# A change to a kernel

A Trainium2 kernel in Tile. Each change is traced through the code before it is run; then its result is given, and at the end why.

## The inputs

From the reference program:

~~~python
D_MODEL = 1024
BATCH = 1
SEQ = 256
DEPTH = 1
HEAD_DIM = 64
Q_BLOCK = 128
A_HEADS = 4
IDX_HEADS = 4
IDX_DIM = 32
DSA_TOPK = 256
B_HEADS = 4
N_NSA_KV = 6
CMP_BLOCK = 32
CMP_STRIDE = 16
CMP_HIDDEN = 256
SLC_BLOCK = 64
SLC_TOPN = 16
WINDOW = 512
FORCE_SCORE = 1e9
C_HEADS = 4
C_VDIM = 2 * HEAD_DIM
N_BUCKETS = 32
MAX_DISTANCE = 128
N_BIAS_HEADS = A_HEADS + B_HEADS + C_HEADS
N_EXPERTS = 32
TOP_K = 4
D_FF = D_MODEL
SWIGLU_LIMIT = 7.0
SWIGLU_ALPHA = 1.702
DN_ALPHA = (2 * DEPTH) ** 0.25
DN_BETA = (8 * DEPTH) ** -0.25
LN_EPS = 1e-5
A_W = A_HEADS * HEAD_DIM
B_W = B_HEADS * HEAD_DIM
C_W = C_HEADS * C_VDIM
IN_SIZES = (A_HEADS * HEAD_DIM, HEAD_DIM, HEAD_DIM,
            IDX_HEADS * IDX_DIM, IDX_DIM, IDX_HEADS,
            B_HEADS * HEAD_DIM, N_NSA_KV * HEAD_DIM, 3 * B_HEADS,
            C_HEADS * 2 * HEAD_DIM, C_HEADS * 2 * HEAD_DIM, C_W,
            3 * D_MODEL)
D_IN = sum(IN_SIZES)
kernel_name = "hybrid_dsa_nsa_diff_moe_deepnorm_adaln"
def setup_inputs(seed: int = 0) -> dict:
    key = jax.random.key(seed)
    ks = jax.random.split(key, 32)
    L, D = DEPTH, D_MODEL
    cmp_in = CMP_BLOCK * HEAD_DIM
    return {
        "x": _normal(ks[0], (BATCH, SEQ, D), 1.0),
        "c": _normal(ks[1], (BATCH, D), 1.0),
        "rel_bias": _normal(ks[2], (N_BUCKETS, N_BIAS_HEADS), 0.5),
        "mod_attn_w": _normal(ks[3], (L, D, 3 * D), 0.1 * D ** -0.5),
        "mod_attn_b": _normal(ks[4], (L, 3 * D), 0.02),
        "w_in": _normal(ks[5], (L, D, D_IN), D ** -0.5),
        "cmp_pos": _normal(ks[6], (L, 2, CMP_BLOCK, HEAD_DIM), 0.1),
        "cmp_w1": _normal(ks[7], (L, 2, cmp_in, CMP_HIDDEN), cmp_in ** -0.5),
        "cmp_w2": _normal(ks[8], (L, 2, CMP_HIDDEN, HEAD_DIM), CMP_HIDDEN ** -0.5),
        "diff_lambda": _normal(ks[9], (L, 4, HEAD_DIM), 0.1),
        "diff_norm_g": 1.0 + _normal(ks[10], (L, C_VDIM), 0.02),
        "w_branch_a": _normal(ks[11], (L, A_W, D), A_W ** -0.5),
        "w_branch_b": _normal(ks[12], (L, B_W, D), B_W ** -0.5),
        "w_branch_c": _normal(ks[13], (L, C_W, D), C_W ** -0.5),
        "w_out": _normal(ks[14], (L, D, D), DN_BETA * D ** -0.5),
        "ln1_g": 1.0 + _normal(ks[15], (L, D), 0.02),
        "ln1_b": _normal(ks[16], (L, D), 0.02),
        "mod_ffn_w": _normal(ks[17], (L, D, 3 * D), 0.1 * D ** -0.5),
        "mod_ffn_b": _normal(ks[18], (L, 3 * D), 0.02),
        "router_w": _normal(ks[19], (L, D, N_EXPERTS), D ** -0.5),
        "router_b": _normal(ks[20], (L, N_EXPERTS), 0.01),
        "exp_w_gu": _normal(ks[21], (L, N_EXPERTS, D, 2 * D_FF), D ** -0.5),
        "exp_b_gu": _normal(ks[22], (L, N_EXPERTS, 2 * D_FF), 0.02),
        "exp_w_down": _normal(ks[23], (L, N_EXPERTS, D_FF, D), DN_BETA * D_FF ** -0.5),
        "exp_b_down": _normal(ks[24], (L, N_EXPERTS, D), 0.02),
        "ln2_g": 1.0 + _normal(ks[25], (L, D), 0.02),
        "ln2_b": _normal(ks[26], (L, D), 0.02),
    }
def setup_inputs(seed=0):
    import zlib
    import numpy as np
    out = dict(_drawn_inputs(seed))
    spreads = {}
    factors = {'cmp_pos': 3.288,
     'diff_lambda': 5.356,
     'diff_norm_g': 6.158,
     'router_b': 4.155,
     'exp_b_gu': 8.0,
     'exp_b_down': 6.38,
     'ln2_g': 2.801,
     'ln2_b': 2.803}
    for name, (base, spread) in spreads.items():
        noise = np.random.default_rng([zlib.crc32(name.encode()), seed]).standard_normal(out[name].shape)
        drawn = base * np.exp(spread * noise) if base else spread * noise
        out[name] = __import__('jax').numpy.asarray(drawn.astype(out[name].dtype))
    for name, factor in factors.items():
        out[name] = (out[name] * factor).astype(out[name].dtype)
    return out
~~~

## The kernel

This version passes the check below. Parts that the changes do not touch are left out, as marked.

~~~python
import math
from contextlib import ExitStack
import numpy as np
import concourse.bass as bass
import concourse.tile as tile
from concourse import mybir
F32 = mybir.dt.float32
F32R = mybir.dt.float32r
I32 = mybir.dt.int32
AF = mybir.ActivationFunctionType
OP = mybir.AluOpType
AX = mybir.AxisListType
S = 256
D = 1024
NE = 32
LAM_INIT = 0.2
ALPHA = 2.0 ** 0.25
EPS = 1e-5
NEG = -1e30
TAKEN = -3e38
BIG = 1000.0
CAP = 128
HALF = 64
RAW_BUFS = 5
AHEAD = 4
CONSTS = {}
def _constants():
    p = np.arange(128)[:, None]
    j = np.arange(128)[None, :]
    parts = [
        ("ident", (p == j)),
        ("upper", (p < j)),
        ("ones", np.ones((128, 128))),
        ("fold", (p % 64 == np.arange(64)[None, :])),
        ("fold16", (p % 16 == np.arange(16)[None, :])),
        ("iota", np.where(j < CAP, j - BIG, 0.0) + 0 * p),
        ("iota_hi", j + CAP - BIG + 0 * p),
        ("iota_dup", j % 64 - BIG + 0 * p),
        ("diag", np.where(j <= p, 0.0, NEG)),
        ("cmp0", np.where(16 * np.arange(32)[None, :] + 31 <= p, 0.0, NEG)),
        ("cmp1", np.where((16 * np.arange(32)[None, :] + 31 <= p + 128) & (np.arange(32)[None, :] < 15), 0.0, NEG)),
        ("iota32", np.arange(32)[None, :] + 0 * p),
        ("key", 31 - np.arange(32)[None, :] + np.where(np.arange(32)[None, :] == 0, 1e6, 0) + 0 * p),
        ("id32", (p % 32 == np.arange(32)[None, :])),
        ("row", p),
    ]
    at, arrays = 0, []
    for name, a in parts:
        a = np.asarray(a, np.float32)
        CONSTS[name] = (at, a.shape[1])
        at += a.shape[1]
        arrays.append(a)
    return np.ascontiguousarray(np.concatenate(arrays, 1))
def _buckets():
    v = np.arange(384)
    d = 255 - v
    n = np.maximum(d, 0)
    nf = np.maximum(n, 1).astype(np.float32)
    large = 16 + (np.log(nf / np.float32(16)) / np.float32(math.log(8.0)) * np.float32(16)).astype(np.int32)
    b = np.where(n < 16, n, np.minimum(large, 31))
    one = np.zeros((33, 384), np.float32)
    one[b[d >= 0], v[d >= 0]] = 1.0
    one[32, d < 0] = NEG
    return one
class Stream:
# ... lines 66 to 78 stand in the diff
        self.at[key] = len(self.todo)
        self.todo.append((key, get, n))
    def high(self, last):
        while self.highs <= min(last, 2 * len(self.todo) - 1):
            half = self.highs
            u, s = divmod(half, 2)
            key, get, n = self.todo[u]
            if s == 0:
                self.cur = self.raw(get(), n)
            m = n // 2
            src = self.cur[:, s * m:(s + 1) * m]
            hi = self.tile("hi", half)
            self.nc.scalar.activation(hi[:, :m], src, AF.Copy)
            self.parts[half] = [src, hi, None, m]
            self.highs += 1
    def low(self, last):
        while self.lows <= min(last, self.highs - 1):
            part = self.parts[self.lows]
            src, hi, _, m = part
            part[2] = self.tile("lo", self.lows)
            self.nc.vector.tensor_sub(part[2][:, :m], src, hi[:, :m].bitcast(F32))
            self.lows += 1
    def ensure(self, half):
        while self.lows <= min(half, 2 * len(self.todo) - 1):
            self.high(self.lows)
            self.low(self.lows)
    def use(self, key, s):
        h = 2 * self.at[key] + s
        if self.extra is None:
            self.ensure(h + self.ahead)
        _, hi, lo, m = self.parts.pop(h)
        return lambda a, w: (hi[:, a:a + w], lo[:, a:a + w])
def body(tc, A, taps=None):
    nc = tc.nc
    ctx = ExitStack()
    V, ACT, PE, POOL = nc.vector, nc.scalar, nc.tensor, nc.gpsimd
    with ctx:
        wp = ctx.enter_context(tc.tile_pool(name="w", bufs=1))
        cp = ctx.enter_context(tc.tile_pool(name="const", bufs=1))
        psp = ctx.enter_context(tc.tile_pool(name="ps", bufs=8, space=bass.MemoryType.PSUM))
        dp = ctx.enter_context(tc.tile_pool(name="dram", bufs=1, space=bass.MemoryType.DRAM))
        ctx.enter_context(tc.manual_schedule(engines={mybir.EngineType.PE, mybir.EngineType.SP, mybir.EngineType.Pool}))
        W = Stream(nc, wp, 3)
        def ps():
            return psp.tile([128, 512], F32, tag="b", name="b")
        def mm(out, x, w, start, stop, **kw):
            PE.matmul(out, x, w, start=start, stop=stop, skip_group_check=True, **kw)
        def mm3(out, w, xh, xl, start, stop):
            mm(out, w[0], xh, start, False)
            mm(out, w[1], xh, False, False)
            mm(out, w[0], xl, False, stop)
        def mm3b(out, xh, xl, w, start, stop):
            mm(out, xh, w[0], start, False)
            mm(out, xh, w[1], False, False)
            mm(out, xl, w[0], False, stop)
        cst = cp.tile([128, A["cst"].shape[1]], F32, name="cst")
        def C(name, rows=128):
            at, n = CONSTS[name]
            return cst[:rows, at:at + n]
        eps = cp.tile([128, 1], F32, name="eps")
        V.memset(eps, EPS)
        scol = cp.tile([128, 8], F32, name="scol")
        pp = cp.tile([128, 2, 64], F32, name="pp")
        cnt = cp.tile([128, 32], F32, name="cnt")
        def s8(shape, name, dt=F32):
            return cp.tile(shape, dt, tag="s8", name=name, bufs=6)
# ... lines 145 to 147 left out
        with p1:
            q = p1.enter_context(tc.tile_pool(name="p1", bufs=1))
            def s4(name, shape=(128, D)):
                return q.tile(list(shape), F32, tag="s4", name=name, bufs=8)
# ... lines 152 to 160 left out
            POOL.dma_start(out=mb, in_=A["moda_b"])
            crow = s4("crow")
            nc.sync.dma_start(out=crow, in_=A["crow"].partition_broadcast(128))
            xT = s8([128, 8, S], "xT")
            moda = {0: W.raw(A["moda"][0])}
            nc.sync.dma_start(out=xT[:, 0:2], in_=A["xT"][:, 0:2])
            wg1 = {0: W.raw(A["wg1"][0], 1504)}
            srow = s4("srow")
# ... lines 169 to 178 left out
            POOL.memset(tab, 1.0)
            def small_loads():
                nc.sync.dma_start(out=ccol, in_=A["ccol"])
                nc.sync.dma_start(out=cst, in_=A["cst"])
                nc.sync.dma_start(out=tab[0:32], in_=A["rel"])
                nc.sync.dma_start(out=onehot, in_=A["onehot"])
                nc.sync.dma_start(out=pos, in_=A["cpos"])
                for dup in range(2):
                    nc.sync.dma_start(out=w2[:, :, :, dup], in_=A["cw2"])
                nc.sync.dma_start(out=dl, in_=A["dlam"].partition_broadcast(128))
                nc.sync.dma_start(out=gC, in_=A["dnorm"].partition_broadcast(128))
                nc.sync.dma_start(out=rw, in_=A["rw"])
                nc.sync.dma_start(out=rb, in_=A["rb"].partition_broadcast(128))
# ... lines 192 to 194 left out
            hh = s8([128, 8, S], "hh", F32R)
            hl = s8([128, 8, S], "hl", F32R)
            g1 = [ps() for _ in range(7)]
            g1w = {}
            def g1_prepare(k):
                r = moda.pop(k) if k in moda else W.raw(A["moda"][k])
                w = wg1.pop(k) if k in wg1 else W.raw(A["wg1"][k], 1504)
                if k in (2, 4, 6):
                    nc.sync.dma_start(out=xT[:, k:k + 2], in_=A["xT"][:, k:k + 2])
                if k == 7:
                    small_loads()
                junk = s4("junk")
# ... lines 207 to 213 left out
                ACT.activation(hh[:, k], ht, AF.Copy)
                V.tensor_sub(hl[:, k], ht, hh[:, k].bitcast(F32))
                for half, pieces in enumerate((
# ... lines 217 to 221 left out
                )):
                    hi, lo = W.tile("hi"), W.tile("lo")
                    def view(t, a, b, how):
                        if how is None:
                            return t[:, a:b]
                        return t[:, a:b].rearrange(how, e=src.shape[-1], c=src.shape[1])
                    for a, b, src, how in pieces:
                        ACT.activation(view(hi, a, b, how), src, AF.Copy)
                    for a, b, src, how in pieces:
                        V.tensor_sub(view(lo, a, b, how), src, view(hi.bitcast(F32), a, b, how))
                    g1w[k, half] = (hi, lo)
            def g1_multiply(k):
                for half in range(2):
                    hi, lo = g1w.pop((k, half))
                    for n in range(7):
                        blk = 7 * half + n
# ... lines 238 to 248 left out
            W.add("u0", lambda: A["wu0"], 1664)
            for u in range(4):
                W.add(("c", u), lambda u=u: A["wck"][u] if u < 2 else A["wcv"][u - 2])
                W.add(("cmp", u), lambda u=u: A["cw1"][u // 2, u % 2])
            for u in range(12):
                W.add(("mg", u), lambda u=u: A["wmg"][u])
            for name, u in (("br", 0), ("br", 1), ("out", 0), ("br", 2), ("out", 1), ("br", 3), ("out", 2), ("out", 3)):
                W.add((name, u), lambda name=name, u=u: A["w" + name][u])
            W.ensure(2)
            qT = s8([128, 8, S], "qT")
            kT = s4("kT", (128, 3, S))
# ... lines 260 to 264 left out
            ACT.activation(ix[:, 0], g1[0][:, 0:256], AF.Copy)
            V.tensor_copy(ix[:, 1], g1[5][:, 0:256])
            ACT.activation(qT[:, 0], g1[0][:, 256:512], AF.Copy, scale=0.125)
            V.tensor_copy(kT[:, 0], g1[5][:, 256:512])
            V.tensor_scalar(qT[:, 7], g1[4][:, 0:256], 0.125, None, op0=OP.mult)
            ACT.activation(kvt[0:64, 0, 0:255], g1[4][0:64, 257:512], AF.Copy)
            ACT.activation(kvt[64:128, 1], g1[4][64:128, 256:512], AF.Copy)
            V.tensor_copy(kv[0:64, 0], g1[4][0:64, 256:512])
            V.tensor_copy(kv[64:128, 1, 0:255], g1[4][64:128, 257:512])
            POOL.dma_start(out=kv[64:128, 0, 0:255], in_=kvt[0:64, 0, 0:255])
            POOL.dma_start(out=kv[0:64, 1], in_=kvt[64:128, 1])
            ACT.activation(qT[:, 1:3], bank(1), AF.Copy, scale=0.125)
            V.tensor_copy(kT[:, 1:3], bank(6))
            ACT.activation(qT[:, 3:5], bank(2), AF.Copy, scale=0.125)
            ACT.activation(qT[:, 5:7], bank(3), AF.Copy, scale=0.125)
            vpad = s4("vpad", (128, 2, 448))
            POOL.memset(vpad, 0.0)
# ... lines 282 to 284 left out
            for s in range(2):
                w = W.use("u0", s)
# ... lines 287 to 297 left out
            POOL.dma_start(out=bd, in_=brow)
            POOL.dma_start(out=skew, in_=bd[:, None, :].to_broadcast([12, 128, 384]))
            src = skew[:]
            def bias_tile(f):
                t = s4("bias", (128, 4, 256))
                POOL.dma_start(out=t, in_=bass.AP(tensor=src.tensor, offset=src.offset + 127 + f * 4 * 128 * 384,
                                                  ap=[[383, 128], [128 * 384, 4], [1, 256]]))
                return t
            for i in range(2):
                ACT.activation(vpad[:, i, 0:384].rearrange("p (c e) -> p c e", c=3)[:, :, 64:128],
                               bb[i][:, 0:192].rearrange("p (c e) -> p c e", c=3), AF.Copy)
# ... lines 309 to 331 left out
            def take(rounds):
                for _ in range(rounds):
# ... lines 334 to 338 left out
            for j in range(2):
# ... lines 340 to 344 left out
                ACT.activation(bs[:, :, 0], blk, AF.Copy)
# ... lines 346 to 348 left out
            def compress(u):
                j, kh = divmod(u, 2)
                for s in range(2):
                    w = W.use(("cmp", u), s)
# ... lines 353 to 357 left out
            ckT = s4("ckT", (128, 4, S))
            bk = [ps(), ps()]
            cv = s4("cv", (128, 2, 512))
            for u in range(2):
                for s in range(2):
                    w = W.use(("c", u), s)
# ... lines 364 to 374 left out
            for u in range(2):
                for s in range(2):
                    w = W.use(("c", 2 + u), s)
                    if u == 0:
                        ACT.activation(ckT[:, 2 * s:2 * s + 2], bk[s].rearrange("p (a t) -> p a t", a=2), AF.Copy)
# ... lines 380 to 386 left out
            for i in range(2):
                ACT.activation(cv[:, i], bb[i], AF.Copy)
            hp = s2("hp", (32, 512))
            ACT.activation(hp, hb[:32], AF.Copy)
# ... lines 391 to 399 left out
            POOL.memset(hidv, 0.0)
            vc = s1("vc", (128, 2, 128))
            POOL.memset(vc, 0.0)
            Pc = s1("Pc", (128, 2, 4, 32))
            POOL.memset(Pc, 0.0)
# ... lines 405 to 454 left out
            def compressed_6():
# ... lines 456 to 458 left out
                ACT.activation(PcT, b[:, 0:256], AF.Copy)
            tg = {}
            tgx = s8([128, 4, 512], "tgx")
            gbank = {}
            def gate_half(u, s):
                w = W.use(("mg", u), s)
# ... lines 465 to 477 left out
            def mod_row(r0, bias_row, done):
                state = {}
                def half(n):
                    if n == 0:
                        state["a"] = s4("acc")
                        POOL.memset(state["a"], 0.0)
                        POOL.dma_start(out=state["a"][0:1, :], in_=A["rows"][bias_row:bias_row + 1])
                    if n % 2 == 0:
                        state["r"] = W.raw(A["modg"][r0 + n // 2])
# ... lines 487 to 493 left out
                return [lambda n=n: half(n) for n in range(8)] + [total]
            def row(i):
                t = s4("row")
                POOL.dma_start(out=t, in_=A["rows"][i].partition_broadcast(128))
                return t
            def g1h_done(b, c):
                if c.start == 0:
                    R["g1h"] = s4("g1h")
                V.tensor_scalar(R["g1h"][:, c], b, 1.0, 0.5, op0=OP.add, op1=OP.mult)
            def scale_done(b, c):
                if c.start == 0:
                    R["G2"], R["B2"], R["ln1g"], R["ln1b"] = s4("G2"), s4("B2"), row(4), row(5)
# ... lines 506 to 509 left out
            def gate2_done(b, c):
                if c.start == 0:
                    R["g2"] = s4("g2")
# ... lines 513 to 517 left out
            oh = s8([128, 8, S], "oh", F32R)
            ol = s8([128, 8, S], "ol", F32R)
# ... lines 520 to 533 left out
            class Map:
# ... lines 535 to 555 left out
                def factor(self):
                    for i, a in SIDES:
                        POOL.tensor_scalar(self.P[:, a], self.P[:, a], self.sm[:, i:i + 1], None, op0=OP.mult)
                def transposes(self):
# ... lines 560 to 563 left out
                    ACT.activation(self.PT, b[:, :384], AF.Copy)
            class PairMap(Map):
# ... lines 566 to 568 left out
                def factor(self):
                    if self.gate is not None:
                        V.tensor_mul(self.sm, self.sm, self.gate)
                    super().factor()
                def product(self):
# ... lines 574 to 578 left out
                    mm(o[:, 128:256], vpad[:, 1, a], self.PT[:, 256:384], False, self.last and self.gate is None)
                    if self.last and self.gate is not None:
                        mm(o[:, 0:256], vc[:, self.k - 2], PcT, False, True)
                def finish(self):
                    if self.last:
                        o = self.o["b"]
                        ACT.activation(oh[:, self.k], o[:, 0:256], AF.Copy)
# ... lines 586 to 613 left out
            def combine(h):
                cb = s15("cb")
                POOL.tensor_tensor(cb[:, LEFT], bias[0][:, h, 128:256], work[:, LEFT], OP.add)
                POOL.tensor_tensor(cb[:, RIGHT], bias[0][:, h, 0:256], work[:, RIGHT], OP.add)
# ... lines 618 to 647 left out
            for step in range(n_maps + 4):
                for f in before.get(step, []):
                    f()
                if pending is not None:
# ... lines 652 to 680 left out
            def rest(n):
                nonlocal pending
                for _ in range(n):
                    if pending is not None:
# ... lines 685 to 699 left out
            for i in range(2):
                b = ps()
                for h in range(4):
                    PE.transpose(b[:, h * 128:(h + 1) * 128], on[i][:, h * 128:(h + 1) * 128], C("ident"))
                b3 = b.rearrange("p (h t) -> p h t", h=4)
                t = slice(i * 128, (i + 1) * 128)
                ACT.activation(oh[:, 4:8, t], b3, AF.Copy)
                V.tensor_sub(ol[:, 4:8, t], b3, oh[:, 4:8, t].bitcast(F32))
            rest(len(halves))
            rest(1)
            for u in range(12):
                W.add((0, u), lambda u=u: A["wexp"][0, u])
            yb, mt = {}, {}
            def branches(dq):
                banks = [ps(), ps(), ps()]
                for s in range(2):
                    w = W.use(("br", dq), s)
                    for g, (k0, k1) in enumerate(((0, 2), (2, 4), (4, 8))):
                        for blk in range(2):
                            for k in range(max(k0, 4 * s), min(k1, 4 * s + 4)):
                                mm3(banks[g][:, blk * 256:blk * 256 + 256], w((k - 4 * s) * 256 + blk * 128, 128),
                                    oh[:, k], ol[:, k], k == k0 and blk == 0, k == k1 - 1)
                yb[dq] = banks
            def merge(dq):
                m = s2("m")
                for g in range(3):
                    t, b = tg[dq, g], yb[dq][g]
                    V.scalar_tensor_tensor(m if g == 0 else t, t, 1.0, b, op0=OP.add, op1=OP.mult)
                    if g:
                        V.tensor_add(m, m, t)
                mh = s2("mh", (128, 2, S), F32R)
                ml = s2("ml", (128, 2, S), F32R)
                m3 = m.rearrange("p (a t) -> p a t", a=2)
                ACT.activation(mh, m3, AF.Copy)
                V.tensor_sub(ml, m3, mh.bitcast(F32))
                mt[dq] = (mh, ml)
            yo = []
            def output(dq):
                if dq == 0:
                    yo.extend([[ps(), ps()], [ps(), ps()]])
                mh, ml = mt[dq]
                w = [W.use(("out", dq), s) for s in range(2)]
                for i in range(2):
                    t = slice(i * 128, (i + 1) * 128)
                    for n in range(2):
                        for k2 in range(2):
                            mm3b(yo[i][n], mh[:, k2, t], ml[:, k2, t], w[k2](n * 512, 512),
                                 dq == 0 and k2 == 0, dq == 3 and k2 == 1)
            branches(0)
            rest(2)
            merge(0)
            branches(1)
            rest(2)
            output(0)
            merge(1)
            for dq in range(2, 4):
                branches(dq)
                rest(2)
                output(dq - 1)
                merge(dq)
            rest(len(rowtasks))
# ... lines 761 to 769 stand in the diff
            ctx.enter_context(tc.manual_schedule(engines={mybir.EngineType.DVE, mybir.EngineType.Activation}))
# ... lines 771 to 785 stand in the diff
                V.tensor_mul(r[:, c], yo[i][n], R["g1h"][:, c])
                V.scalar_tensor_tensor(r[:, c], xr[i][:, c], ALPHA, r[:, c], op0=OP.mult, op1=OP.add)
                V.bn_stats(out=st[i][:, n * 6:n * 6 + 6], in_=r[:, c])
            def spread(i):
                V.bn_aggr(out=mv[i], in_=st[i])
                ACT.activation(rs[i][:, 0:1], mv[i][:, 1:2], AF.Sqrt, bias=eps[:])
            def norm(i):
                V.reciprocal(rs[i][:, 0:1], rs[i][:, 0:1])
                V.scalar_tensor_tensor(rs[i][:, 1:2], mv[i][:, 0:1], -1.0, rs[i][:, 0:1], op0=OP.mult, op1=OP.mult)
                for c in halves:
                    ACT.activation(xr[i][:, c], x1[:, i, c], AF.Identity, bias=rs[i][:, 1:2], scale=rs[i][:, 0:1])
            def modulate(i):
                V.tensor_mul(h2[:, i], xr[i], R["G2"])
                V.tensor_add(h2[:, i], h2[:, i], R["B2"])
            def turn_norm(i):
                for g in range(2):
                    b = ps()
                    for c in range(4):
                        PE.transpose(b[:, c * 128:(c + 1) * 128], xr[i][:, (4 * g + c) * 128:(4 * g + c + 1) * 128],
                                     C("ident"))
                    ACT.activation(xnT[:, 4 * g:4 * g + 4, i * 128:(i + 1) * 128],
                                   b.rearrange("p (c t) -> p c t", c=4), AF.Copy)
            def logits(i):
                for k in range(8):
                    mm(lgp[:, i * 32:i * 32 + 32], xnT[:, k, i * 128:(i + 1) * 128], rwg[:, k], False, k == 7)
            ACT.activation(rs[0], eps.to_broadcast([128, 2]), AF.Sqrt)
            add(0, 0)
            add(0, 1)
            spread(0)
            add(1, 0)
            norm(0)
            add(1, 1)
            spread(1)
            V.tensor_tensor(rwg, rw, cols[:, 0, :, None].to_broadcast([128, 8, 32]), OP.mult)
            V.tensor_add(rb, rb, lgp[:, 64:96])
            turn_norm(0)
# ... lines 822 to 832 stand in the diff
            v8 = sm("v8", (128, 2, 8))
            gt4, eq4, pre, mask = (sm(n, (128, 2, 32)) for n in ("gt4", "eq4", "pre", "mask"))
            left = sm("left", (128, 2))
            ex = sm("ex", (128, 2, 32))
            es = sm("es", (128, 2))
            V.tensor_tensor(lg, lgp[:, 0:64].rearrange("p (i e) -> p i e", i=2),
                            rb[:, None, :].to_broadcast([128, 2, 32]), OP.add)
            for i in range(2):
                V.max(out=v8[:, i], in_=lg[:, i])
            fourth = v8[:, :, 3:4].to_broadcast([128, 2, 32])
            V.tensor_tensor(ex, lg, v8[:, :, 0:1].to_broadcast([128, 2, 32]), OP.subtract)
            ACT.activation(ex, ex, AF.Exp)
            V.tensor_tensor(gt4, lg, fourth, OP.is_gt)
            V.tensor_tensor(eq4, lg, fourth, OP.is_equal)
            V.tensor_reduce(left, gt4, axis=AX.X, op=OP.add)
            V.tensor_scalar(left, left, -1.0, 4.0, op0=OP.mult, op1=OP.add)
            for i in range(2):
                V.tensor_tensor_scan(pre[:, i], eq4[:, i], eq4[:, i], 0.0, op0=OP.add, op1=OP.max)
            for i in range(2):
                V.scalar_tensor_tensor(pre[:, i], pre[:, i], left[:, i:i + 1], eq4[:, i], op0=OP.is_le, op1=OP.mult)
            V.tensor_add(mask, gt4, pre)
            b = ps()
            mm(b[:, 0:32], C("upper"), mask[:, 0], True, True)
            mm(b[:, 32:64], C("ones"), mask[:, 0], True, False)
            mm(b[:, 32:64], C("upper"), mask[:, 1], False, True)
            mm(b[:, 64:96], C("ones"), mask[:, 0], True, False)
            mm(b[:, 64:96], C("ones"), mask[:, 1], False, True)
            V.tensor_mul(ex, ex, mask)
            V.tensor_reduce(es, ex, axis=AX.X, op=OP.add)
            V.reciprocal(es, es)
            V.tensor_tensor(pp[:, :, 32:64], ex, es[:, :, None].to_broadcast([128, 2, 32]), OP.mult)
            V.scalar_tensor_tensor(pp[:, :, 0:32], b[:, 0:64].rearrange("p (i e) -> p i e", i=2), -BIG, mask,
# ... lines 865 to 871 stand in the diff
            for i in range(2):
                engine.tensor_scalar(sel[:, i, cols], C(iota), src[:, i, p:p + 1], None, op0=OP.is_equal)
        first, side, last, turn = {}, {}, {}, {}
        def at(table, t, f):
            table.setdefault(t, []).append(f)
        def run(table, t):
            for f in table.pop(t, []):
                f()
        class Group:
            def __init__(self, src, wide, narrow, iota="iota"):
                self.src, self.wide, self.narrow, self.iota = src, wide, narrow, iota
                self.cols = [p for p in (wide, narrow) if p is not None]
                self.X = None
            def choose(self, engine=POOL):
                w, n = self.wide is not None, self.narrow is not None
                self.X = self.X or (s8([128, 8, 256], "X0", F32R),
                                    mp.tile([128, 8, 128], F32R, tag="X1", name="X1", bufs=2))
                self.sel = mp.tile([128, 2, 256], F32R, tag="sel", name="sel", bufs=2)
                self.selT = mp.tile([128, 2, 256], F32R, tag="selT", name="selT", bufs=2)
                self.wsl = mp.tile([128, 2], F32, tag="wsl", name="wsl", bufs=2)
                if w:
                    choose(self.sel, slice(0, 128), self.iota, self.src, self.wide, engine)
                if n:
                    choose(self.sel, slice(128 * w, 128 * w + 128), "iota_dup", self.src, self.narrow)
            def gather(self, t, c2, s):
                tok = (tokh, tokl)[s]
                wide, narrow = self.wide is not None, self.narrow is not None
                width = 128 * wide + 64 * narrow
                b = ps()
                for c in range(2):
                    for i in range(2):
                        mm(b[:, c * width:(c + 1) * width], tok[:, i, (2 * c2 + c) * 128:(2 * c2 + c + 1) * 128],
                           self.sel[:, i, 0:width], i == 0, i == 1)
                bv = b[:, 0:2 * width].rearrange("p (c w) -> p c w", c=2)
                k = slice(2 * c2, 2 * c2 + 2)
                def out():
                    if s == 0:
                        a = 0 if wide else 128
                        ACT.activation(self.X[0][:, k, a:a + width], bv, AF.Copy)
                    else:
                        if wide:
                            ACT.activation(self.X[1][:, k, 0:128], bv[:, :, 0:128], AF.Copy)
                        if narrow:
                            V.tensor_copy(self.X[0][:, k, 192:256], bv[:, :, 128 * wide:])
                at(side, t + 2, out)
            def slots(self, t):
                n = len(self.cols)
                b = ps()
                for s in range(n):
                    for i in range(2):
                        PE.transpose(b[:, s * 256 + i * 128:s * 256 + i * 128 + 128],
                                     self.sel[:, i, s * 128:s * 128 + 128].bitcast(F32), C("ident"))
                at(side, t + 2, lambda: ACT.activation(
                    self.selT[:, 0:n], b[:, 0:n * 256].rearrange("p (s t) -> p s t", s=n), AF.Copy))
            def weights(self, t):
                n = len(self.cols)
                b = ps()
                for s, p in enumerate(self.cols):
                    for i in range(2):
                        mm(b[:, s:s + 1], self.sel[:, i, s * 128:s * 128 + 128].bitcast(F32),
                           self.src[:, i, 32 + p:33 + p], i == 0, i == 1)
                at(side, t + 2, lambda: V.tensor_scalar(self.wsl[:, 0:n], b[:, 0:n], 0.5, None, op0=OP.mult))
# ... lines 934 to 949 left out
        class Expert:
            def __init__(self, G, key, p, wide, bias, t0):
                self.G, self.key, self.wide, self.bias, self.t0 = G, key, wide, bias, t0
                self.slot = int(G.wide is not None and not wide)
                self.gm, self.th, self.act, self.fold, self.y = {}, {}, {}, {}, {}
            def step(self, h):
                u, s = divmod(h, 2)
                w = W.use((self.key, u), s)
                X, wide = self.G.X, self.wide
                if u < 8:
# ... lines 960 to 973 left out
                    if kh == 1 and s == 1:
                        mm(b, self.bias, bgu[:, c * 512:(c + 1) * 512], False, True)
# ... lines 976 to 1004 left out
            def wide_part(self, f, up, b):
                t = self.t0 + 8 * f + 4 * up + 4
                if not up:
                    return self.gate(f, b, 512, t)
                at(side, t, lambda: self.up(f, b, 512))
                def turned():
                    z = ps()
                    for j in range(4):
                        PE.transpose(z[:, j * 128:(j + 1) * 128], self.gm[f][:, j * 128:(j + 1) * 128], C("ident"))
                    ah, al = self.act[f] = t2k("ah", 3, F32R), t2k("al", 2, F32R)
                    at(first, t + 2, lambda: ACT.activation(ah, z, AF.Copy))
                    at(last, t + 2, lambda: V.tensor_sub(al, z, ah.bitcast(F32)))
                at(turn, t + 1, turned)
            def narrow_part(self, f, up, b):
                t = self.t0 + 8 * f + 4 * up + 4
                gu = t2k("gu", 2)
                at(first if f and up else side, t, lambda: ACT.activation(gu, b, AF.Copy))
                def folded():
                    if not up:
                        self.fold[f] = ps()
                    for j in range(4):
                        mm(self.fold[f][:, up * 256 + j * 64:up * 256 + j * 64 + 64], gu[:, j * 128:(j + 1) * 128],
                           C("fold"), True, True)
                    if not up:
                        self.gate(f, self.fold[f][:, 0:256], 256, t + 2)
                early = 1 if f and up else 0
                at(turn, t + 1 - early, folded)
                if not up:
                    return
                ah = t2k("ah", 3, F32R)
                self.act[f] = (ah, None)
                a3 = ah.rearrange("p (c s) -> p c s", c=4)
                def low():
                    g3 = self.gm[f][:, 0:256].rearrange("p (c s) -> p c s", c=4)
                    V.tensor_sub(a3[:, :, 64:128], g3, a3[:, :, 0:64].bitcast(F32))
                def high():
                    g3 = self.gm[f][:, 0:256].rearrange("p (c s) -> p c s", c=4)
                    ACT.activation(a3[:, :, 0:64], g3, AF.Copy)
                at(side, t + 2 - early, lambda: self.up(f, self.fold[f][:, 256:512], 256))
                at(first, t + 3 - early, high)
                at(last, t + 3 - early, low)
            def leave(self, n):
                y, t = self.y[n], self.t0 + 22 + 2 * n
                wsl = self.G.wsl[:, self.slot:self.slot + 1]
                yh, yl = t2k("yh", 2, F32R), t2k("yl", 2, F32R)
                at(side, t, lambda: ACT.activation(yh, y, AF.Copy, scale=wsl))
                at(side, t + 1, lambda: V.scalar_tensor_tensor(yl, y, wsl, yh.bitcast(F32), op0=OP.mult,
                                                               op1=OP.subtract))
                def scatter():
                    for i in range(2):
                        for yy in (yh, yl):
                            mm(acc[i][n], self.G.selT[:, self.slot, i * 128:(i + 1) * 128], yy, False, False)
                at(turn, t + 1, scatter)
        def sweep(experts, total, base):
            for t in range(total + 2):
                run(first, t)
                W.high(base + t + AHEAD + 1)
                run(side, t)
                W.low(base + t + AHEAD)
                run(last, t)
                if t < total:
                    experts[t // 24].step(t % 24)
# ... lines 1067 to 1072 stand in the diff
                for i in range(2):
                    mm(b[:, c * 128:(c + 1) * 128], h2[:, i, (4 * g + c) * 128:(4 * g + c + 1) * 128],
                       G0.sel[:, i, 0:128].bitcast(F32), i == 0, i == 1)
            b3, k = b.rearrange("p (c w) -> p c w", c=4), slice(4 * g, 4 * g + 4)
            ACT.activation(G0.X[0][:, k, 0:128], b3, AF.Copy)
            V.tensor_sub(G0.X[1][:, k], b3, G0.X[0][:, k, 0:128].bitcast(F32))
        tokh = s8([128, 2, D], "tokh", F32R)
        tokl = s8([128, 2, D], "tokl", F32R)
        key = mp.tile([128, 32], F32, name="key")
        kj = mp.tile([128, 32], F32, name="kj")
        kcol = mp.tile([128, 2], F32, name="kcol")
        perm = mp.tile([128, 32], F32, name="perm")
        permr = mp.tile([128, 2, 32], F32R, name="permr")
        one0 = mp.tile([128, 1], F32R, name="one0")
        order = mp.tile([1, 33], I32, name="order")
        ppT = mp.tile([64, S], F32, name="ppT")
        pq = mp.tile([128, 2, 64], F32, name="pq")
        bdn = mp.tile([64, D], F32, tag="gacc", name="bdn")
        V.tensor_copy(one0, C("id32")[:, 0:1])
        POOL.dma_start(out=bdn[32:64, 0:D], in_=A["bdn"])
        for i in range(2):
            at(last, 1 + i, lambda i=i: ACT.activation(tokh[:, i], h2[:, i], AF.Copy))
            at(last, 2 + i, lambda i=i: V.tensor_sub(tokl[:, i], h2[:, i], tokh[:, i].bitcast(F32)))
        at(turn, 7, lambda: G0.slots(7))
        at(turn, 9, lambda: G0.weights(9))
        def sort_1():
            V.scalar_tensor_tensor(key, cnt, 32.0, C("key"), op0=OP.mult, op1=OP.add)
            V.scalar_tensor_tensor(kj, key, 1.0, C("id32"), op0=OP.mult, op1=OP.mult, accum_out=kcol[:, 0:1])
            V.scalar_tensor_tensor(kj, key, kcol[:, 0:1], C("ones")[:, 0:32], op0=OP.is_gt, op1=OP.mult,
                                   accum_out=kcol[:, 1:2])
            V.tensor_scalar(perm, C("iota32"), kcol[:, 1:2], None, op0=OP.is_equal)
            V.tensor_copy(permr[:, 0], perm)
            V.tensor_scalar(permr[:, 1], perm, 0.5, None, op0=OP.mult)
            V.tensor_reduce(order[:, 32:33], cnt[0:1, :], axis=AX.X, op=OP.max)
        def sort_2():
            b = ps()
            mm(b[0:1, 0:32], C("row", 32), perm[0:32], True, True)
            z = ps()
            for i in range(2):
                PE.transpose(z[:64, i * 128:(i + 1) * 128], pp[:, i], C("ident"))
            def out():
                V.tensor_copy(order[:, 0:32], b[0:1, 0:32])
                ACT.activation(ppT, z[:64, 0:256], AF.Copy)
            at(side, 1, out)
        def sort_3():
            for s in range(2):
                b = ps()
                rows = slice(32 * s, 32 * s + 32)
                for i in range(2):
                    mm(b[:, i * 32:i * 32 + 32], ppT[rows, i * 128:(i + 1) * 128], perm[rows], True, True,
                       tile_position=(32 * s, 0))
                at(side, 3, lambda s=s, b=b: V.tensor_copy(pq[:, :, 32 * s:32 * s + 32],
                                                           b[:, 0:64].rearrange("p (i e) -> p i e", i=2)))
        def sort_4():
            acc.extend([[ps(), ps()], [ps(), ps()]])
            for i in range(2):
                for n in range(2):
                    mm(acc[i][n], ppT[32:64, i * 128:(i + 1) * 128], bdn[32:64, n * 512:(n + 1) * 512], True, False,
                       tile_position=(32, 0))
        at(side, 0, sort_1)
        at(turn, 0, sort_2)
        at(turn, 2, sort_3)
# ... lines 1135 to 1137 left out
        def add_units(key, p):
            state = {}
            def get(u):
                if "r" not in state:
                    state["r"] = rank_of(p)
                return A["wexp"][bass.ds(state["r"], 1), u].rearrange("a p c -> p (a c)")
            for u in range(12):
                W.add((key, u), lambda u=u: get(u))
        groups = [G0] + [Group(pq, a, a + 15) for a in range(1, 16)] + [Group(pq, None, 31)]
        places = [(G0, 0, True)]
        for G in groups[1:]:
            if G.wide is not None:
                places.append((G, G.wide, True))
            if G.narrow is not None:
# ... lines 1152 to 1166 left out
        sweep(experts, 24 * len(experts), 2 * W.at[0, 0])
        lnr = s8([128, 2048], "lnr")
        lng, lnb = lnr[:, :D], lnr[:, D:]
        nc.sync.dma_start(out=lng, in_=A["rows"][6].partition_broadcast(128))
        nc.sync.dma_start(out=lnb, in_=A["rows"][7].partition_broadcast(128))
        g2 = mp.tile([128, D], F32, tag="gacc", name="g2")
        nc.sync.dma_start(out=g2, in_=g2d.partition_broadcast(128))
        most = nc.values_load(order[0:1, 32:33], min_val=0, max_val=S)
        with tc.If(most > CAP):
            for p in range(8):
# ... lines 1177 to 1181 left out
                sweep([more], 24, 2 * W.at[("more", p), 0])
        rr = [W.pool.tile([128, 2048], F32, tag="raw", name="raw", bufs=RAW_BUFS)[:, :D] for _ in range(2)]
        st, mv, rs = ([mp.tile([128, w], F32, tag=t, name=t, bufs=2) for _ in range(2)]
# ... lines 1185 to 1200 left out
        for c in halves:
            r = rr[0][:, c]
            ACT.activation(r, r, AF.Identity, bias=rs[0][:, 1:2], scale=rs[0][:, 0:1])
            POOL.tensor_tensor(r, r, lng[:, c], OP.mult)
            POOL.tensor_tensor(r, r, lnb[:, c], OP.add)
# ... lines 1206 to 1208 left out
        for n, c in enumerate(halves):
# ... lines 1210 to 1212 left out
            nc.sync.dma_start(out=A["out"][0][:, c], in_=rr[0][:, c])
            nc.scalar.dma_start(out=A["out"][1][:, c], in_=r)
def layouts(inp):
# ... lines 1216 to 1233 left out
    at = np.cumsum([0, 256, 64, 64, 128, 32, 4, 256, 384, 12, 512, 512, 512, 3072])
# ... lines 1235 to 1256 left out
    o["bgu"] = c(f["exp_b_gu"][0].reshape(32, 2, 512, 2).transpose(0, 1, 3, 2).reshape(32, 2048))
# ... lines 1258 to 1277 left out
~~~

## The check

Each version is built for the chip and then run in the instruction-level simulator with its race detector on. The run must end, and the outputs must be finite and agree with the reference within bounds. A version can fail by a data race, a semaphore race, a deadlock, NaN or inf, wrong values, a read of memory that it has not written, or a refusal by the build. The simulator fills memory that was never written with NaN and refuses most reads of bytes that still belong to an earlier tile. Tile gives a tile its slot at its first write; tiles of one tag take their slots in the order in which the code first writes them, while other ready work may be reordered; a deadlock over slots is found when the kernel is built.

## Change 1, to the kernel above

~~~diff
--- before.py
+++ after.py
@@ -66,13 +66,13 @@
     def __init__(self, nc, pool, ahead):
         self.nc, self.pool, self.ahead = nc, pool, ahead
         self.todo, self.highs, self.lows, self.parts, self.at = [], 0, 0, {}, {}
-        self.extra = None
+        self.extra, self.phase = None, 0
     def raw(self, ap, n=2048):
         r = self.pool.tile([128, 2048], F32, tag="raw", name="raw", bufs=RAW_BUFS)
         self.nc.sync.dma_start(out=r[:, :n], in_=ap)
         return r
     def tile(self, tag, half=None):
-        if self.extra is not None and half % 7 < 3:
+        if self.extra is not None and (half - self.phase) % 7 < 3:
             return self.extra.tile([128, 1024], F32R, tag=tag + "2", name=tag, bufs=3)
         return self.pool.tile([128, 1024], F32R, tag=tag, name=tag, bufs=4)
     def add(self, key, get, n=2048):
@@ -761,9 +761,18 @@
             lgp = ps()
             cols = sm("cols", (128, 2, 8))
             rwg = s1("rwg", (128, 8, 32))
+            bgr = s8([64, 2048], "bgr")
+            bgu = s8([64, 2048], "bgu", F32R)
+            for s in range(2):
+                POOL.dma_start(out=bgr[32 * s:32 * s + 32, :], in_=A["bgu"])
+            ACT.activation(bgu, bgr, AF.Copy)
+            xr = [s4("xr") for _ in range(2)]
+            for i in range(2):
+                POOL.dma_start(out=xr[i], in_=A["x"][i])
             for n, t in enumerate((R["G2"], R["B2"])):
                 POOL.dma_start(out=modd[n:n + 1], in_=t[0:1])
             POOL.dma_start(out=cols, in_=modd.rearrange("n (k p) -> p n k", p=128))
+            W.ahead = 1
             output(3)
             for k in range(8):
                 mm(lgp[:, 64:96], cols[:, 1, k:k + 1].to_broadcast([128, 128]), rw[:, k], k == 0, k == 7)
@@ -771,15 +780,8 @@
             xnT = s8([128, 8, S], "xnT")
             h2 = s8([128, 2, D], "h2")
             x1 = s8([128, 2, D], "x1")
-            bgr = s8([64, 2048], "bgr")
-            bgu = s8([64, 2048], "bgu", F32R)
             lg = sm("lg", (128, 2, 32))
-            xr = [s4("xr") for _ in range(2)]
             st, mv, rs = ([sm(f"{n}{i}", (128, w)) for i in range(2)] for n, w in (("st", 12), ("mv", 2), ("rs", 2)))
-            for i in range(2):
-                POOL.dma_start(out=xr[i], in_=A["x"][i])
-            for s in range(2):
-                POOL.dma_start(out=bgr[32 * s:32 * s + 32, :], in_=A["bgu"])
             halves = (slice(0, 512), slice(512, 1024))
             def add(i, n):
                 r, c = x1[:, i], halves[n]
@@ -822,11 +824,11 @@
             norm(1)
             modulate(0)
             logits(0)
-            ACT.activation(bgu, bgr, AF.Copy)
             turn_norm(1)
             logits(1)
             modulate(1)
             V.tensor_sub(bgu[32:64], bgr[32:64], bgu[32:64].bitcast(F32))
+            W.ensure(2 * W.at[0, 0] + 1)
             for i in range(2):
                 POOL.tensor_tensor(x1[:, i], xr[i], R["ln1g"], OP.mult)
                 POOL.tensor_tensor(x1[:, i], x1[:, i], R["ln1b"], OP.add)
@@ -865,7 +867,7 @@
                                    op0=OP.add, op1=OP.mult)
             V.tensor_copy(cnt, b[:, 64:96])
         mp = ctx.enter_context(tc.tile_pool(name="moe", bufs=1))
-        W.extra = mp
+        W.extra, W.phase = mp, W.highs
         def t2k(name, bufs, dt=F32):
             return mp.tile([128, 512], dt, tag=name, name=name, bufs=bufs)
         def choose(sel, cols, iota, src, p, engine=POOL):
@@ -1067,6 +1069,8 @@
                 run(turn, t)
         G0 = Group(pp, 0, None)
         G0.choose(V)
+        W.high(2 * W.at[0, 0] + 4)
+        W.low(2 * W.at[0, 0] + 4)
         for g in range(2):
             b = ps()
             for c in range(4):
~~~

### Trace

1. Hunks.
- `__init__`, `tile`: new `phase`; pool choice becomes `(half - phase) % 7 < 3` ("hi2"/"lo2", 3 slots in `mp`; "hi"/"lo", 4 slots in `wp`).
- Before `output(3)`: `bgr`, `bgu` (tag "s8", bufs=6), their two Pool DMAs, the ACT copy and `xr` (tag "s4", bufs=8) with its loads move up; `W.ahead = 1`.
- The old sites of these, and the later ACT copy, are removed.
- `W.ensure(B+1)` after the `bgu[32:64]` subtraction, with B = `2 * W.at[0, 0]`.
- `W.phase = W.highs`.
- `W.high(B+4)`, `W.low(B+4)` after `G0.choose(V)`.

2. Stream positions. The entries are u0 (1), c/cmp (8), mg (12), br/out (8), so `at[0,0]` = 29 and B = 58. ("out",2) is halves 54, 55 and ("out",3) is 56, 57. `output(2)` runs with ahead 3 and ensures up to 58, so `highs` = `lows` = 59. With ahead 1, `output(3)` ensures 57 and 58, which adds nothing; before the change it prepared 59 and 60. `ensure(59)` then prepares 59, and `phase` = 60.

3. Do halves 58 and 59 get "hi" slots? When 58 is written, 55, 56, 57, 58 fill the four slots; 58 needs 54's slot, freed by `output(2)` matmuls. That call is unchanged. Half 59 needs 55's slot, long released. Its `src` is the second half of the raw tile loaded at 58, so no new DMA is issued.

4. After `extra` is set, 60, 61, 62 have offsets 0, 1, 2 and take all three "hi2"/"lo2" slots. In `sweep`, t=0 calls `high(63)`, `low(62)`. Half 63 goes to "hi" beside 58 and 59, and t=1 puts 64 in the fourth slot. At t=2, 65 needs 58's slot, read by step 0, traced two trips earlier. At t=3, 66 takes 59's (step 1); at t=4, 67 takes 60's (step 2). In steady state each half takes the slot of the half seven back, while the preparation runs five ahead. The last trip is clamped by `2 * len(self.todo) - 1`. No slot waits on a later step.

5. Raw slots: `high(62)` loads entries 30 and 31; five slots hold 29 to 31 easily. Entries 29 to 40 are static `A["wexp"][0, u]`, added before these calls, so `rank_of` is not reached early.

6. "s8" count: can `bgr` and `bgu` get slots before `output(3)`? Printed first writes in order: xT, hh, hl, qT, tgx, oh, ol. Readers of xT and qT are in the projection and attention parts. hh, hl and tgx serve the gates, consumed by the `merge` calls; oh and ol are last read in `branches(3)`. All of these are traced before the new site, so six slots free up without anything behind the Pool DMAs. Lines 145 to 147, 152 to 160 and 465 to 477 are left out and could hold further "s8" tiles. Afterwards bgr, bgu, x1, xnT, h2 make five live tiles, the same set as before; X0 is the sixth, and tokh and tokl follow the release of bgr and xnT unchanged.

7. "s4" count for `xr`: live are g1h, G2, B2, ln1g and ln1b, five, plus two `xr` makes seven, within bufs=8. Does g2 or an "acc"/"row" tile need something queued behind the `xr` DMAs on Pool's fixed order? In the old order only the `modd` and `cols` DMAs, `output(3)` and the `lgp` matmuls stood between. The `modd` DMAs read G2 and B2, which `modulate` reads again, so they free no slot. `output(3)` reads mh, ml ("s2") and weights; `cols` is `sm`, `rw` stays live until `rwg`, which already depended on `add` after `xr`. The row tasks finish in `rest(len(rowtasks))`, earlier still. No cycle appears in the printed lines.

8. `bgu` data: the DMAs write rows 0:32 and 32:64 of `bgr`, all 64 rows, before the ACT copy reads them. The copy now precedes the manual schedule for ACT, but Tile tracks the read and the later in-place `tensor_sub`, whose inputs both start at partition 32. PE's `output(3)` does not depend on the copy.

9. Neighbours of the new calls: ACT copies of halves 59 to 62 wait on SP loads and free slots. DVE subtractions wait on those copies, and `G0.choose(V)` precedes them. Each `low` follows its `high`, so `parts[h][2]` is set before `use` pops it. Tag sizes are unchanged, so space does not grow.

10. Nothing certain fails. The riskiest new access is the `xr` load at seven of eight "s4" slots ahead of the `modd` DMAs on the fixed Pool order, closed by `rest(len(rowtasks))` preceding it and by `modulate` keeping G2 and B2 live regardless. A slot deadlock from unprinted tiles remains the residual risk; the version should pass.

Verdict before the run: it passes the check (chance of passing: 77 in 100).

### Result

The version passed the check.

## Why change 1 passed

A near version deadlocked:

~~~text
DeadlockException: Deadlock detected!
Tile hi_3118 (needed by I-3119, InstActivation from kernel.py::91) is waiting for a slot of tag 'hi' (without tag= or offset=, a tile's tag is its name) of pool 'w' (bufs=4); all of that tag's slots are held by hi_2882, hi_3057, hi_3112, hi_3114.
Tile raw_3327 (needed by I-3328, InstDMACopy from kernel.py::72) is waiting for a slot of tag 'raw' (without tag= or offset=, a tile's tag is its name) of pool 'w' (bufs=5); all of that tag's slots are held by raw_3116, raw_3183, raw_3216, raw_3264, raw_3292.
If the tiles on a line above must be live at the same time, raise bufs= for their tag or give some of them another tag.
[cut]
~~~

From that version to this one:

~~~diff
--- before.py
+++ after.py
@@ -67,5 +67,5 @@
         self.nc, self.pool, self.ahead = nc, pool, ahead
         self.todo, self.highs, self.lows, self.parts, self.at = [], 0, 0, {}, {}
-        self.extra = None
+        self.extra, self.phase = None, 0
     def raw(self, ap, n=2048):
         r = self.pool.tile([128, 2048], F32, tag="raw", name="raw", bufs=RAW_BUFS)
@@ -73,5 +73,5 @@
         return r
     def tile(self, tag, half=None):
-        if self.extra is not None and half % 7 < 3:
+        if self.extra is not None and (half - self.phase) % 7 < 3:
             return self.extra.tile([128, 1024], F32R, tag=tag + "2", name=tag, bufs=3)
         return self.pool.tile([128, 1024], F32R, tag=tag, name=tag, bufs=4)
@@ -868,5 +868,5 @@
             V.tensor_copy(cnt, b[:, 64:96])
         mp = ctx.enter_context(tc.tile_pool(name="moe", bufs=1))
-        W.extra = mp
+        W.extra, W.phase = mp, W.highs
         def t2k(name, bufs, dt=F32):
             return mp.tile([128, 512], dt, tag=name, name=name, bufs=bufs)
~~~

The weak place is `W.high(2 * W.at[0, 0] + 4)`, which prepares halves 60 to 62 (`at[0, 0]` is 29) before the ACT copy that writes `G0.X[0]`. ACT is under `manual_schedule` there, so these copies must get slots without waiting on any expert step. The deciding rule: Tile keeps a tile in its slot until its readers finish, and the code gives "hi" `bufs=4`.

`W.phase = W.highs` is 60, so `(half - self.phase) % 7 < 3` gives 0, 1, 2 and the three halves take the three fresh "hi2" slots.

The near version used `half % 7 < 3`, giving 4, 5, 6, so all three went to "hi" beside 58 and 59: five tiles for four slots. The message names no halves, but hi_2882, hi_3057, hi_3112, hi_3114 are likely 58 to 61 and hi_3118 is likely 62. Half 62 needs 58's slot, freed by expert step 0, which reads `G0.X`, written on ACT behind the blocked copy. The "raw" line likely follows from it: raw_3116 feeds that copy.

In the original kernel half 62 also took 58's slot, but inside `sweep`, after `G0.X` was written. The deadlock yields no program; this version on a chip is not run.

The trace in hindsight. Step 4 decided it: halves 60, 61, 62 at offsets 0, 1, 2 fill "hi2"/"lo2", and 65, 66, 67 reuse the slots of 58, 59, 60. One clause of step 9 was false: `G0.choose(V)` precedes the subtractions of halves 60 to 62 only, since `W.ensure(2 * W.at[0, 0] + 1)` traces that of half 59 before it; the outcome does not depend on this. Step 4 did not state the cycle through `G0.X` that the phase avoids, and step 10 ranked the `xr` load riskiest, while the near version broke at the "hi" slots. Step 2 rested on left-out lines for other `W.use` calls, step 6 for the readers of `hh`, `hl`, `tgx`, and step 7 for which "s4" tiles stay live. The pass settles the doubt about a slot deadlock on "s8" and "s4" at build.

To carry over. When prefetch into slot-limited tags moves earlier on an engine with a fixed order, map each prefetched index to its tag and count the live tiles against `bufs`. If one must wait, check that the reader freeing its slot needs nothing queued behind it on that engine.
